# A change to a kernel

A Trainium2 kernel in Tile for eight cores. Each change is traced through the code before it is run; then its result is given, and at the end why.

## The inputs

From the reference program:

~~~python
D_MODEL = 1024
BATCH = 1
SEQ = 512
DEPTH = 1
MEM_LEN = 256
RMS_EPS = 1e-6
SB_HEADS = 16
SB_HEAD_DIM = 64
SB_WIDTH = SB_HEADS * SB_HEAD_DIM
SB_BLOCK = 128
CONV_WIDTH = D_MODEL
CONV_K = 3
IN_COLS = 3 * SB_WIDTH + 3 * CONV_WIDTH + 2 * D_MODEL
IN_SPLITS = (SB_WIDTH, 2 * SB_WIDTH, 3 * SB_WIDTH,
             3 * SB_WIDTH + CONV_WIDTH, 3 * SB_WIDTH + 2 * CONV_WIDTH, 3 * SB_WIDTH + 3 * CONV_WIDTH,
             3 * SB_WIDTH + 3 * CONV_WIDTH + D_MODEL)
XATTN_HEADS = 4
XATTN_HEAD_DIM = D_MODEL // XATTN_HEADS
PEER_HEADS = 8
PEER_N_KEYS = 128
PEER_N_EXPERTS = PEER_N_KEYS * PEER_N_KEYS
PEER_KEY_DIM = 256
PEER_HALF = PEER_KEY_DIM // 2
PEER_TOPK = 16
PEER_TOKEN_CHUNK = 128
kernel_name = "hybrid_sb_shortconv_xmem_peer"
_drawn_inputs = setup_float32
def setup_float32(seed: int = 0) -> dict:
    key = jax.random.key(0)
    ks = jax.random.split(key, 24)
    def w(k, shape, fan_in):
        return jax.random.normal(k, shape, jnp.float32) * (fan_in ** -0.5)
    def gain(k, shape):
        return 1.0 + 0.02 * jax.random.normal(k, shape, jnp.float32)
    L = DEPTH
    return {
        "x": jax.random.normal(ks[0], (BATCH, SEQ, D_MODEL), jnp.float32),
        "mem": jax.random.normal(ks[1], (BATCH, MEM_LEN, D_MODEL), jnp.float32),
        "norm_mix": gain(ks[2], (L, D_MODEL)),
        "w_in": w(ks[3], (L, D_MODEL, IN_COLS), D_MODEL),
        "conv_w": w(ks[4], (L, CONV_K, CONV_WIDTH), CONV_K),
        "w_branch_attn": w(ks[5], (L, SB_WIDTH, D_MODEL), SB_WIDTH),
        "w_branch_conv": w(ks[6], (L, CONV_WIDTH, D_MODEL), CONV_WIDTH),
        "w_out": w(ks[7], (L, D_MODEL, D_MODEL), D_MODEL),
        "norm_xattn": gain(ks[8], (L, D_MODEL)),
        "norm_mem": gain(ks[9], (L, D_MODEL)),
        "xattn_wq": w(ks[10], (L, D_MODEL, XATTN_HEADS * XATTN_HEAD_DIM), D_MODEL),
        "xattn_wk": w(ks[11], (L, D_MODEL, XATTN_HEADS * XATTN_HEAD_DIM), D_MODEL),
        "xattn_wv": w(ks[12], (L, D_MODEL, XATTN_HEADS * XATTN_HEAD_DIM), D_MODEL),
        "xattn_wo": w(ks[13], (L, XATTN_HEADS * XATTN_HEAD_DIM, D_MODEL), XATTN_HEADS * XATTN_HEAD_DIM),
        "norm_ffn": gain(ks[14], (L, D_MODEL)),
        "peer_w_query": w(ks[15], (L, D_MODEL, PEER_HEADS * PEER_KEY_DIM), D_MODEL),
        "peer_sub_keys": w(ks[16], (L, PEER_HEADS, 2, PEER_N_KEYS, PEER_HALF), PEER_HALF),
        "peer_u": w(ks[17], (L, PEER_N_EXPERTS, D_MODEL), D_MODEL),
        "peer_v": w(ks[18], (L, PEER_N_EXPERTS, D_MODEL), PEER_HEADS),
        "norm_final": gain(ks[19], (D_MODEL,)),
    }
def setup_float32(seed=0):
    import zlib
    import numpy as np
    out = dict(_drawn_inputs(seed))
    spreads = {}
    factors = {'norm_xattn': 8.0, 'norm_mem': 6.338, 'norm_final': 8.047, 'norm_ffn': 8.0}
    for name, (base, spread) in spreads.items():
        noise = np.random.default_rng([zlib.crc32(name.encode()), seed]).standard_normal(out[name].shape)
        drawn = base * np.exp(spread * noise) if base else spread * noise
        out[name] = __import__('jax').numpy.asarray(drawn.astype(out[name].dtype))
    for name, factor in factors.items():
        out[name] = (out[name] * factor).astype(out[name].dtype)
    return out
def setup_inputs():
    return {k: jnp.asarray(v).astype(jnp.bfloat16) for k, v in setup_float32(0).items()}
~~~

## The kernel

This version passes the check below. Parts that the changes do not touch are left out, as marked.

~~~python
import math
import concourse.bass as bass
import concourse.tile as tile
from concourse import mybir
from concourse.kernels.custom_comms import mesh
F32 = mybir.dt.float32
F16 = mybir.dt.float16
BF = mybir.dt.bfloat16
I32 = mybir.dt.int32
ACT = mybir.ActivationFunctionType
ALU = mybir.AluOpType
AX = mybir.AxisListType
G = [list(range(8))]
ENG = mybir.EngineType
EIGHT = ("core_a", "core_b", "hbm")
NEG = -30000.0
def input_shard_spec():
    return {
        "conv_w": (None, None, EIGHT),
        "xattn_wk": (None, None, EIGHT),
        "xattn_wv": (None, None, EIGHT),
        "peer_w_query": (None, None, EIGHT),
        "peer_sub_keys": (None, EIGHT, None, None, None),
        "peer_u": (None, EIGHT, None),
        "peer_v": (None, EIGHT, None),
    }
def kernel(tc, ins, outs):
    nc = tc.nc
    out = outs[0][0]
    pid = nc.sync.partition_id()
    pe, dve, act, pool, sp = nc.tensor, nc.vector, nc.scalar, nc.gpsimd, nc.sync
    with tc.sbuf_pool(name="const", bufs=1) as cst, tc.sbuf_pool(name="wbig", bufs=9) as wbig:
        identh = cst.tile([128, 128], F16, name="identh")
        identb = cst.tile([128, 128], BF, name="identb")
        negtri = cst.tile([128, 128], F16, name="negtri")
        negone = cst.tile([128, 128], F16, name="negone")
        onesb = cst.tile([128, 128], BF, name="onesb")
        madd = cst.tile([128, 128], F16, name="madd")
        sel = cst.tile([128, 16], F16, name="sel")
        selK = cst.tile([128, 8, 128], F16, name="selK")
        selB = cst.tile([128, 8, 16], F32, name="selB")
        epst = cst.tile([128, 1], F32, name="epst")
        dve.memset(epst[:], 1e-6)
        ln4 = cst.tile([128, 1], F32, name="ln4")
# ... lines 45 to 58 left out
        gmix_rows = cst.tile([8, 128], BF, name="gmix_rows")
        gmix = cst.tile([128, 8], F32, name="gmix")
        gain_rows = cst.tile([16, 128], BF, name="gain_rows")
        gains = cst.tile([128, 16], F32, name="gains")
        gxat, gffn = gains[:, 0:8], gains[:, 8:16]
        cw_rows = cst.tile([3, 128], BF, name="cw_rows")
        cw = cst.tile([128, 3], F32, name="cw")
        warmt = cst.tile([128, 512], BF, name="warmt")
        dve.memset(warmt[:], 0.0)
        gfin = cst.tile([128, 128], BF, name="gfin")
        k_all = cst.tile([128, 8, 256], F16, name="k_all")
        v_all = cst.tile([128, 8, 256], F16, name="v_all")
        yg = cst.tile([128, 8, 4, 64], F16, name="yg")
        xoT = cst.tile([128, 8, 64], F32, name="xoT")
        h1 = cst.tile([128, 8, 64], F32, name="h1")
        h2 = cst.tile([128, 8, 64], F32, name="h2")
        h2h = cst.tile([128, 4, 8, 16], F16, name="h2h")
        keysT = cst.tile([128, 2, 128], BF, name="keysT")
        xg = [cst.tile([128, 8, 4, 64], F16, name=f"xg{hf}") for hf in range(2)]
        iota_key = cst.tile([128, 2, 128], I32, name="iota_key")
        iota_pq = cst.tile([128, 112], I32, name="iota_pq")
        iota16 = cst.tile([128, 2, 16, 16], F16, name="iota16")
        iotaR = cst.tile([128, 128, 8], F16, name="iotaR")
        def rstd_of(dst, src, parts):
            t = cst.tile([parts, src.shape[-1]], F32, name="rs_ln", tag="rs_ln", bufs=2)
            act.activation(t[:], src, ACT.Ln, bias=epst[0:parts], scale=1.0 / 1024)
            act.activation(dst, t[:], ACT.Exp, scale=-0.5)
        def explog():
            tc.keep_in_program_order(act.preload_act_table_set("natural_log_exp_and_others"))
        SYNC = mybir.DependencyInfo(mybir.DependencyClass.Sync, mybir.DependencyReason.DATA)
        NOSYNC = mybir.DependencyInfo(mybir.DependencyClass.NoSync, mybir.DependencyReason.DATA)
        chain = []
        gate = []
        def chained(dma):
            if len(chain) >= 3:
                tc.add_manual_dep(dma.ins, chain[-3].ins.name, SYNC, reason="shallow load queue")
            while gate:
                tc.add_manual_dep(dma.ins, gate.pop().ins.name, SYNC, reason="exchange first")
            if chain:
                tc.add_manual_dep(dma.ins, chain[-1].ins.name, NOSYNC, reason="in order")
            chain.append(dma)
        def wload(src, name):
            t = wbig.tile([128, 4, 1024], BF, name=name, tag="w8")
            v = src.rearrange("(k p) n -> p k n", p=128)
            for hf in range(2):
                chained(sp.dma_start(out=t[:, 2 * hf:2 * hf + 2], in_=v[:, 2 * hf:2 * hf + 2]))
            return t
        def wload2(w, name):
            return [wload(w[0, 512 * i:512 * i + 512], name + str(i)) for i in range(2)]
        wqry = cst.tile([128, 8, 256], BF, name="wqry")
        def peer(lp, psp, UT, ga, Gr):
            def xgk(k):
                return xg[k // 4][:, :, k % 4, :]
            def gav(e):
                return ga[e // 8][:, e % 8].rearrange("p (t r i) -> p r t i", t=4, r=8)
            qh = lp.tile([128, 2, 512], F16, name="qh")
            lstT = [lp.tile([48, 8, 2, 16], F16, name=f"lstT{p}") for p in range(2)]
            L = [lp.tile([128, 3, 2, 16], F16, name=f"L{p}") for p in range(2)]
            Gs = [lp.tile([128, 8, 16, 32], F16, name=f"Gs{p}") for p in range(2)]
            umm = {}
            qmm = {}
            def query_mm(s, h, kh):
                if kh == 0:
                    qmm[s, h] = psp.tile([128, 8, 32], F32, name="mm", tag="mm", bufs=4)
                for k in range(4 * kh, 4 * kh + 4):
                    pe.matmul(qmm[s, h][:], lhsT=wqry[:, k, 128 * s:128 * s + 128], rhs=xgk(k)[:, :, 32 * h:32 * h + 32],
                              start=(k == 0), stop=(k == 7))
            def query_copy(s, h):
                src = qmm[s, h][:].rearrange("p r (t i) -> p r t i", t=2)
                dst = qh[:, s, 256 * h:256 * h + 256].rearrange("p (t r i) -> p r t i", t=2, r=8)
                if s:
                    dve.tensor_copy(dst, src)
                else:
                    act.copy(dst, src)
            def query(s, h):
                for kh in range(2):
                    query_mm(s, h, kh)
                query_copy(s, h)
            def u_half(e, kh):
                if kh == 0:
                    umm[e] = psp.tile([128, 8, 64], F32, name="mm", tag="mm", bufs=4)
                for k in range(4 * kh, 4 * kh + 4):
                    pe.matmul(umm[e][:], lhsT=UT[:, e, k, :], rhs=xgk(k), start=(k == 0), stop=(k == 7))
            def u_mm(e):
                u_half(e, 0)
                u_half(e, 1)
            def ut_late(e):
                tp = psp.tile([128, 8, 128], BF, name="gp", tag="gp", bufs=2)
                for k in range(8):
                    pe.transpose(tp[:, k], up[e // 4][:, e % 4, 128 * k:128 * k + 128], identb[:])
                act.copy(UT[:, e], tp[:])
            def gelu(e):
                act.activation(gav(e), umm[e][:].rearrange("p r (t i) -> p r t i", t=4), ACT.Gelu_apprx_tanh)
            st = [{}, {}]
            def scores(p):
                sc = psp.tile([128, 2, 2, 128], F32, name="sc", tag="tk", bufs=2)
                for t in range(2):
                    for s in range(2):
                        pe.matmul(sc[:, t, s], lhsT=qh[:, s, 256 * p + 128 * t:256 * p + 128 * t + 128],
                                  rhs=keysT[:, s, :], start=True, stop=True)
                st[p]["sc"] = sc
            def tl(name, shape, dt):
                return lp.tile(shape, dt, name=name, tag=name, bufs=1)
# ... lines 162 to 206 left out
            def gexp(p):
                d = st[p]
                ge = tl("ge", [128, 2, 16], F32)
                act.activation(ge[:], d["dl"][:], ACT.Exp)
                d["ge"] = ge
# ... lines 212 to 237 left out
            def send_lists(p):
                pl = psp.tile([48, 2, 128], F16, name="pl", tag="tk", bufs=2)
                for t in range(2):
                    pe.transpose(pl[:, t], st[p]["lst"][:, t].rearrange("p a b -> p (a b)"), identh[:])
                for t in range(2):
                    act.copy(lstT[p][:, :, t, :], pl[:, t].rearrange("p (r i) -> p r i", r=8))
                mesh.tile_mesh_alltoall_device(tc, L[p][:], lstT[p][:], "R (q k) S t i -> S (R k) q t i", sizes={"k": 16},
                                               replica_groups=G, stream="g")
            AB = {}
            def onehot(c):
                A = lp.tile([128, 128, 8], F16, name="A", tag="A", bufs=2)
                B = lp.tile([128, 128, 8], F16, name="B", tag="B", bufs=2)
                Lf = L[c // 4][:].rearrange("p q t i -> p q (t i)")
                def bc(q):
                    return Lf[:, q, 8 * (c % 4):8 * (c % 4) + 8].unsqueeze(1).to_broadcast([128, 128, 8])
                dve.tensor_tensor(out=B[:], in0=iotaR[:], in1=bc(1), op=ALU.is_equal)
                dve.tensor_tensor(out=A[:], in0=iotaR[:], in1=bc(0), op=ALU.is_equal)
                dve.tensor_tensor(out=A[:], in0=A[:], in1=bc(2), op=ALU.mult)
                AB[c] = A, B
            def gmm(c):
                A, B = AB[c]
                for g in range(2):
                    p = psp.tile([128, 4, 128], F32, name="gp", tag="gp", bufs=2)
                    for l in range(4):
                        pe.matmul(p[:, l], lhsT=B[:, :, 4 * g + l], rhs=A[:, :, 4 * g + l], start=True, stop=True)
                    l0 = 8 * (c % 4) + 4 * g
                    act.copy(Gs[c // 4][:].rearrange("p s i l -> p l (s i)")[:, l0:l0 + 4, :], p[:])
            def send_g(p):
                mesh.tile_mesh_alltoall_device(tc, Gr[p][:], Gs[p][:], "R p S i l -> S p R i l", replica_groups=G, stream="g")
            def gamul(p, e):
                gv = ga[e // 8][:, e % 8, 256 * p:256 * p + 256].rearrange("p (t r i) -> p r t i", t=2, r=8)
                dve.tensor_tensor(out=gv, in0=gv, in1=Gr[p][:, :, e, :].rearrange("p r (t i) -> p r t i", t=2), op=ALU.mult)
            part = [lp.tile([128, 1024], F16, name="part", tag="part", bufs=2) for t in range(4)]
            rcv_all = wbig.tile([128, 4, 1024], F16, name="rcv", tag="w8")
            rcv = [rcv_all[:, t] for t in range(4)]
            fg = [lp.tile([128, 8, 128], BF, name="fg", tag="fg", bufs=2) for t in range(4)]
            def v_half(t, hf, between=None):
                p = psp.tile([128, 512], F32, name="mm", tag="mm", bufs=4)
                for e in range(16):
                    if e == 8 and between:
                        between()
                    pe.matmul(p[:], lhsT=ga[e // 8][:, e % 8, 128 * t:128 * t + 128],
                              rhs=vp[e // 4][:, e % 4, 512 * hf:512 * hf + 512], start=(e == 0), stop=(e == 15))
                if hf:
                    dve.tensor_copy(part[t][:, 512:1024], p[:])
                else:
                    act.copy(part[t][:, 0:512], p[:])
            def v_quarter(c):
                p = psp.tile([128, 256], F32, name="mm", tag="mm", bufs=4)
                for e in range(16):
                    pe.matmul(p[:], lhsT=ga[e // 8][:, e % 8, 384:512], rhs=vp[e // 4][:, e % 4, c:c + 256], start=(e == 0),
                              stop=(e == 15))
                act.copy(part[3][:, c:c + 256], p[:])
            fsum = {}
            def fin(t, hf):
                if hf == 0:
                    fsum[t] = psp.tile([128, 128], F32, name="fs", tag="tk", bufs=2)
                    pe.matmul(fsum[t][:], lhsT=h2h[:, t].rearrange("p k i -> p (k i)"), rhs=identh[:], start=True, stop=False)
                p = fsum[t]
                for k in range(4 * hf, 4 * hf + 4):
                    last = pe.matmul(p[:], lhsT=selK[:, k, :], rhs=rcv[t][:, 128 * k:128 * k + 128], start=False, stop=(k == 7))
                if hf == 0:
                    return
                finmm[t] = last
                fj = lp.tile([128, 128], F32, name="fj", tag="fj", bufs=2)
                ss = lp.tile([128, 1], F32, name="ss", tag="ss", bufs=2)
                act.activation(fj[:], p[:], ACT.Square, accum_out=ss[:])
                fsum[t] = p, ss
            finmm = {}
            def store(t):
                dma = sp.dma_start(out=out[128 * t:128 * t + 128], in_=fg[t][:])
                if t == 2:
                    tc.add_manual_dep(dma.ins, finmm[3].ins.name, SYNC, reason="exchange first")
            def fin2(t):
                p, ss = fsum[t]
                pr = psp.tile([128, 1], F32, name="fr", tag="gp", bufs=2)
                pe.matmul(pr[:], lhsT=selB[:].rearrange("p k i -> p (k i)"), rhs=ss[:], start=True, stop=True)
                frs = lp.tile([128, 1], F32, name="frs", tag="frs", bufs=2)
                rstd_of(frs[:], pr[:], 128)
                fo = lp.tile([128, 128], BF, name="fo", tag="fo", bufs=2)
                dve.scalar_tensor_tensor(out=fo[:], in0=p[:], scalar=frs[:], in1=gfin[:], op0=ALU.mult, op1=ALU.mult)
                if t == 3:
                    for hf, eng in ((0, sp), (1, act)):
                        g = lp.tile([128, 4, 128], BF, name=f"fgl{hf}")
                        mesh.tile_mesh_allgather_device(tc, g[:], fo[64 * hf:64 * hf + 64], "R (k i) d -> S (R i) k d",
                                                        sizes={"k": 4}, replica_groups=G, stream=f"o{hf}")
                        eng.dma_start(out=out[384:512, 512 * hf:512 * hf + 512], in_=g[:])
                    return
                mesh.tile_mesh_allgather_device(tc, fg[t][:], fo[:], "R (k i) d -> S (R i) k d", sizes={"k": 8},
                                                replica_groups=G, stream="o")
                if t != 2:
                    store(t)
            def exchange(t, c0=0, c1=1024):
                mesh.tile_mesh_alltoall_device(tc, rcv[t][:, c0:c1], part[t][:, c0:c1], "R (S i) d -> S (R i) d",
                                               replica_groups=G)
            with tc.manual_schedule(engines={ENG.PE, ENG.Activation, ENG.DVE}):
                for kh in range(2):
                    u_half(0, kh)
                    query_mm(0, 0, kh)
                    query_mm(1, 0, kh)
# ... lines 338 to 405 left out
                for hf in range(2):
                    fin(2, hf)
                fin2(2)
                fin(3, 0)
                fin(3, 1)
                store(2)
                fin2(3)
        with tc.sbuf_pool(name="early", bufs=1) as ep, tc.psum_pool(name="ps_e", bufs=1) as psp:
            def ps(shape, dt=F32):
                return psp.tile(shape, dt, name="ps", tag="ps", bufs=3)
            xt = []
            def xload(eng, i):
                t = ep.tile([128, 1024], BF, name=f"xt{i}", tag="xt", bufs=4)
                eng.dma_start(out=t[:], in_=ins["x"][0, 128 * i:128 * i + 128])
                xt.append(t)
            def gload(i, n):
                dst = gain_rows[8 * i - 8:8 * i] if i else gmix_rows[:]
                tc.keep_in_program_order(act.dma_start(out=dst, in_=ins[n][0].rearrange("(k p) -> k p", p=128)))
# ... lines 424 to 432 left out
            def wcol(name, off, width):
                t = ep.tile([128, 8, width], BF, name=name)
                sp.dma_start(out=t[:], in_=win[:, :, bass.ds(pid * width + off, width)])
                return t
# ... lines 437 to 445 left out
            for i in range(2):
                t = ep.tile([128, 1024], BF, name=f"mt{i}", tag="xt", bufs=4)
                sp.dma_start(out=t[:], in_=ins["mem"][0, 128 * i:128 * i + 128])
                mt.append(t)
            mnT = cst.tile([128, 8, 256], F16, name="mnT")
            gm = ep.tile([128, 8], F32, name="gm")
            gmem_r = ep.tile([128, 8], BF, name="gmem_r")
            sp.dma_start(out=gmem_r[:], in_=ins["norm_mem"][0].rearrange("(p k) -> p k", k=8))
            wk = ep.tile([128, 8, 128], BF, name="wk")
            wv = cst.tile([128, 8, 128], BF, name="wv")
            sp.dma_start(out=wk[:], in_=ins["xattn_wk"][0].rearrange("(p k) n -> p k n", k=8))
            sp.dma_start(out=wv[:], in_=ins["xattn_wv"][0].rearrange("(p k) n -> p k n", k=8))
            xo = ep.tile([64, 1024], BF, name="xo")
            for i in range(4):
                sp.dma_start(out=xo[16 * i:16 * i + 16], in_=ins["x"][0, bass.ds(pid * 16 + 128 * i, 16)])
            wba = wload2(ins["w_branch_attn"], "wba")
            wbc = wload2(ins["w_branch_conv"], "wbc")
            wout = [wload(ins["w_out"][0, 0:512], "wout0")]
            wout1_src = ins["w_out"][0, 512:1024].rearrange("(k p) n -> p k n", p=128)
            wout.append(wbig.tile([128, 4, 1024], BF, name="wout1", tag="w8"))
            def warm(n):
                p = psp.tile([128, 512], F32, name="z4", tag="z4", bufs=1)
                for k in range(n):
                    pe.matmul(p[:], lhsT=onesb[:], rhs=warmt[:], start=True, stop=True)
            xnT = ep.tile([128, 4, 8, 128], F16, name="xnT")
            def norm_trans(xs, dst, g, strided):
                tp = ps([128, 8, 128], F16)
                for k in range(8):
                    src = xs[:].rearrange("t (p k) -> t k p", k=8)[:, k] if strided else xs[:, 128 * k:128 * k + 128]
                    pe.transpose(tp[:, k], src, identh[:])
                dve.tensor_tensor(out=dst, in0=tp[:], in1=g.unsqueeze(2).to_broadcast([128, 8, 128]), op=ALU.mult)
            def proj(w, c0=0):
                p = ps([128, 512])
                for k in range(8):
                    pe.matmul(p[:].rearrange("p (t i) -> p t i", t=4), lhsT=w[:, k, c0:c0 + 128], rhs=xnT[:, :, k, :],
                              start=(k == 0), stop=(k == 7))
                return p
            def proj_into(p, w, t0, t1):
                for k in range(8):
                    pe.matmul(p[:].rearrange("p (t i) -> p t i", t=4)[:, t0:t1], lhsT=w[:, k, :], rhs=xnT[:, t0:t1, k, :],
                              start=(k == 0 and t0 == 0), stop=(k == 7), skip_group_check=True)
            rsa = ep.tile([128, 4], F32, name="rsa")
            rsb = ep.tile([128, 512], F32, name="rsb")
            rsb2 = ep.tile([128, 512], F32, name="rsb2")
            ssa = ep.tile([128, 4], F32, name="ssa")
            onesh = cst.tile([128, 128], F16, name="onesh")
            dve.memset(onesh[:], 1.0)
            def x_sq(i):
                junk = ep.tile([128, 1024], BF, name="junk", tag="junk", bufs=1)
                act.activation(junk[:], xt[i][:], ACT.Square, accum_out=ssa[:, i:i + 1])
            def x_trans(i):
                ta = ps([128, 5, 128], BF)
                tb = psp.tile([128, 3, 128], BF, name="tb", tag=f"z{2 + i % 2}", bufs=1)
                for k in range(8):
                    pe.transpose(ta[:, k] if k < 5 else tb[:, k - 5], xt[i][:, 128 * k:128 * k + 128], identb[:])
                dve.tensor_tensor(out=xnT[:, i, 0:5], in0=ta[:], op=ALU.mult,
                                  in1=gmix[:, 0:5].unsqueeze(2).to_broadcast([128, 5, 128]))
                for k in range(5, 8):
                    act.mul(xnT[:, i, k], tb[:, k - 5], gmix[:, k:k + 1])
            with tc.manual_schedule(engines={ENG.PE, ENG.Activation, ENG.DVE}):
                warm(8)
                x_sq(0)
                x_sq(1)
                tg = ps([128, 8], BF)
                pe.transpose(tg[:], gmix_rows[:], identb[0:8, 0:8])
                dve.tensor_copy(gmix[:], tg[:])
                x_trans(0)
                x_trans(1)
                warm(1)
                pq = psp.tile([128, 512], F32, name="z0", tag="z0", bufs=1)
                pk = psp.tile([128, 512], F32, name="z1", tag="z1", bufs=1)
                x_trans(2)
                proj_into(pq, w_q, 0, 2)
                x_trans(3)
                x_sq(2)
                junk2 = ep.tile([128, 1024], BF, name="junk2")
                dve.tensor_tensor_reduce(out=junk2[:], in0=xt[3][:], in1=xt[3][:], scale=1.0, scalar=0.0, op0=ALU.mult,
                                         op1=ALU.add, accum_out=ssa[:, 3:4])
                proj_into(pq, w_q, 2, 3)
                proj_into(pq, w_q, 3, 4)
                rstd_of(rsa[:], ssa[:], 128)
                prs = ps([128, 4, 128])
                dg = ep.tile([128, 4, 128], F16, name="dg")
                dve.tensor_tensor(out=dg[:], in0=identh[:].unsqueeze(1).to_broadcast([128, 4, 128]), op=ALU.mult,
                                  in1=rsa[:].unsqueeze(2).to_broadcast([128, 4, 128]))
                proj_into(pk, w_k, 0, 4)
                pe.matmul(prs[:], lhsT=onesh[:], rhs=dg[:], start=True, stop=True)
                act.copy(rsb[:], prs[:].rearrange("p t i -> p (t i)"))
                pool.tensor_tensor(out=rsb2[:], in0=rsb[:], in1=rsb[:], op=ALU.mult)
            qz = [ep.tile([128, 512], F16, name=f"qz{h}") for h in range(2)]
            kT = ep.tile([128, 512], F16, name="kT")
            vz = [ep.tile([128, 4, 128], F16, name=f"vz{h}") for h in range(2)]
            for h in range(2):
                pool.memset(qz[h][:], 0.0)
                pool.memset(vz[h][:], 0.0)
            pool.memset(selK[:], 0.0)
            pool.iota(iota_key[:], pattern=[[0, 2], [1, 128]], base=0, channel_multiplier=0)
            pool.iota(iota_pq[:, 0:64], pattern=[[1, 64]], base=0, channel_multiplier=0)
            pool.iota(iota_pq[:, 64:112].rearrange("a (b c) -> a b c", c=4), pattern=[[16, 12], [1, 4]], base=64,
                      channel_multiplier=0)
            pool.iota(iota16[:], pattern=[[0, 2], [0, 16], [1, 16]], base=0, channel_multiplier=0,
                      allow_small_or_imprecise_dtypes=True)
            pool.iota(iotaR[:], pattern=[[1, 128], [0, 8]], base=0, channel_multiplier=0,
                      allow_small_or_imprecise_dtypes=True)
            for k in range(8):
                pool.tensor_copy(selK[:, k, 16 * k:16 * k + 16], sel[:])
            pool.tensor_copy(selB[:], sel[:].unsqueeze(1).to_broadcast([128, 8, 16]))
            a2a1 = ep.tile([128, 8, 4, 64], F16, name="a2a1")
            def a1(item):
                return a2a1[:, :, item, :].rearrange("p s (t i) -> p t s i", t=4)
            def tsi(ap):
                return ap.rearrange("p (t s i) -> p t s i", t=4, s=8)
            spt, wt, eg = {}, {}, {}
            zb = [psp.tile([128, 512], F32, name=f"z{i}", tag=f"z{i}", bufs=1) for i in range(5)]
# ... lines 560 to 565 left out
            def zmm(j, h, first):
                z = zs[j, h]
                pe.matmul(z, lhsT=kT[:, 128 * j:128 * j + 128], rhs=qz[h][:, 128 * j:512], start=first, stop=False,
                          skip_group_check=True)
                pe.matmul(z[:, 0:128], lhsT=identh[:], rhs=madd[:], start=False, stop=True, skip_group_check=True)
            def softplus(j):
                for h in range(2):
                    spt[j, h] = ep.tile([128, 512 - 128 * j], F16, name=f"sp{j}{h}")
                    act.activation(spt[j, h][:], zs[j, h], ACT.Softplus)
            def weights(j):
                def mms(h):
                    z = zs[j, h]
                    for jj in range(3, j, -1):
                        pe.matmul(z[:, 128 * (jj - j):], lhsT=negone[:], rhs=spt[jj, h][:], start=False, stop=False,
                                  skip_group_check=True)
                    pe.matmul(z, lhsT=negtri[:], rhs=spt[j, h][:], start=False, stop=True, skip_group_check=True)
                if j == 2:
                    mms(0)
                for h in range(2):
                    if j == 2 and h == 0:
                        mms(1)
                    elif j != 2:
                        mms(h)
                    wt[j, h] = ep.tile([128, 512 - 128 * j], F16, name=f"w{j}{h}")
                    act.activation(wt[j, h][:], zs[j, h], ACT.Exp)
            with tc.manual_schedule(engines={ENG.PE, ENG.Activation, ENG.DVE}):
                for h in range(2):
                    dve.scalar_tensor_tensor(out=qz[h][64 * h:64 * h + 64], in0=pq[64 * h:64 * h + 64], scalar=0.125,
                                             in1=rsb[64 * h:64 * h + 64], op0=ALU.mult, op1=ALU.mult)
                dve.tensor_tensor(out=kT[:], in0=pk[:], in1=rsb[:], op=ALU.mult)
                pv = ps([128, 4, 128])
                for j in range(4):
                    for k in range(8):
                        pe.matmul(pv[:, j], lhsT=xnT[:, j, k, :], rhs=w_v[:, k, :],
                                  start=(k == 0), stop=(k == 7))
                for h in range(2):
                    dve.tensor_tensor(out=vz[h][:, :, 64 * h:64 * h + 64], in0=pv[:, :, 64 * h:64 * h + 64], op=ALU.mult,
                                      in1=rsa[:].unsqueeze(2).to_broadcast([128, 4, 64]))
                for h in range(2):
                    zmm(1, h, True)
# ... lines 606 to 619 left out
                mss = ep.tile([128, 2], F32, name="mss")
# ... lines 621 to 624 left out
                for b in range(2):
                    eg[b] = ep.tile([128, 512], F32, name="eg", tag="f5", bufs=6)
# ... lines 627 to 629 left out
                mrs = ep.tile([128, 2], F32, name="mrs")
                rstd_of(mrs[:], mss[:], 128)
                pcx = proj(w_cx)
                cx = ep.tile([128, 512], F32, name="cx", tag="f5", bufs=6)
                dve.tensor_tensor(out=cx[:], in0=pcx[:], in1=rsb2[:], op=ALU.mult)
                mxs = [ep.tile([128, 1024], F16, name=f"xs{i}") for i in range(2)]
# ... lines 636 to 638 left out
                u = ep.tile([128, 514], F32, name="u")
# ... lines 640 to 643 left out
                t1 = ep.tile([128, 512], F32, name="t1", tag="f5", bufs=6)
# ... lines 645 to 657 left out
                for j in range(4):
                    for h in range(2):
                        pe.matmul(py[:, 128 * j:512], lhsT=vz[h][:, j, :], rhs=wt[j, h][:], start=(j == 0 and h == 0),
                                  stop=(j == 3 and h == 1))
                gate.append(dve.tensor_copy(a1(0), tsi(py[:])))
                mesh.tile_mesh_alltoall_device(tc, yg[:], a2a1[:], "R p S q l -> S p R q l", replica_groups=G)
                for hf in range(2):
                    chained(sp.dma_start(out=wout[1][:, 2 * hf:2 * hf + 2], in_=wout1_src[:, 2 * hf:2 * hf + 2]))
                wq = wload2(ins["xattn_wq"], "wq")
                px = ps([128, 8, 64], BF)
                for k in range(8):
                    pe.transpose(px[:, k], xo[:, 128 * k:128 * k + 128], identb[0:64, 0:64])
                act.copy(xoT[:], px[:])
                kown = cst.tile([128, 256], F16, name="kown")
                pkm = ps([128, 256])
                for k in range(8):
                    pe.matmul(pkm[:], lhsT=wk[:, k, :], rhs=mnT[:, k, :], start=(k == 0), stop=(k == 7))
                act.copy(kown[:], pkm[:])
                mesh.tile_mesh_allgather_device(tc, k_all[:], kown[:], "R p f -> S p R f", replica_groups=G, stream="kv")
                vown = cst.tile([128, 256], F16, name="vown")
                pvm = ps([128, 2, 128])
                for m in range(2):
                    for k in range(8):
                        pe.matmul(pvm[:, m], lhsT=mnT[:, k, 128 * m:128 * m + 128], rhs=wv[:, k, :], start=(k == 0),
                                  stop=(k == 7))
                act.copy(vown[:].rearrange("p (m c) -> p m c", m=2), pvm[:])
                mesh.tile_mesh_allgather_device(tc, v_all[:], vown[:], "R p f -> S p R f", replica_groups=G, stream="kv")
                warm(1)
                wo = wload2(ins["xattn_wo"], "wo")
                keys = cst.tile([128, 2, 128], BF, name="keys")
                chained(sp.dma_start(out=keys[:], in_=ins["peer_sub_keys"][0, 0].rearrange("c n d -> n c d")))
                up = [wload(ins["peer_u"][0, 0:512], "u0")]
                chained(sp.dma_start(out=wqry[:], in_=ins["peer_w_query"][0].rearrange("(k p) n -> p k n", p=128)))
        with tc.sbuf_pool(name="ut", bufs=1, reuse_waits="tile") as utp:
            UT = utp.tile([128, 16, 8, 128], BF, name="UT")
            with tc.sbuf_pool(name="mid", bufs=1, reuse_waits="tile") as mp, \
                    tc.psum_pool(name="ps_m", bufs=1, reuse_waits="tile") as psp:
                def ps(shape, dt=F32):
                    return psp.tile(shape, dt, name="ps", tag="ps", bufs=5)
                def dense(w, rhs_of):
                    p = [ps([128, 4, 64]) for nh in range(2)]
                    for kq in range(4):
                        for n in range(8):
                            for k in range(2 * kq, 2 * kq + 2):
                                pe.matmul(p[n // 4][:, n % 4], lhsT=w[kq // 2][:, k % 4, 128 * n:128 * n + 128], rhs=rhs_of(k),
                                          start=(n % 4 == 0 and k == 0), stop=(k == 7), skip_group_check=True)
                    return p
                def utrans(*es, on=None):
                    for e in es:
                        tp = psp.tile([128, 8, 128], BF, name="tp", tag="tp", bufs=3)
                        for k in range(8):
                            pe.transpose(tp[:, k], up[e // 4][:, e % 4, 128 * k:128 * k + 128], identb[:])
                        if on is act or (on is None and e % 2):
                            act.copy(UT[:, e], tp[:])
                        else:
                            dve.tensor_copy(UT[:, e], tp[:])
                def rows(hf):
                    return slice(4 * hf, 4 * hf + 4)
                def norm_cols(h, g, dst, between, scale=1.0, bias=0.0):
                    sq = mp.tile([128, 8, 64], BF, name="sq", tag="sq", bufs=2)
                    p = ps([128, 64])
                    for hf in range(2):
                        between(hf)
                        act.activation(sq[:, rows(hf)], h[:, rows(hf)], ACT.Square)
                        for k in range(4 * hf, 4 * hf + 4):
                            pe.matmul(p[:], lhsT=onesb[:], rhs=sq[:, k, :], start=(k == 0), stop=(k == 7))
                        dve.scalar_tensor_tensor(out=dst[:, rows(hf)], in0=h[:, rows(hf)], scalar=scale,
                                                 in1=g[:, rows(hf)].unsqueeze(2).to_broadcast([128, 4, 64]),
                                                 op0=ALU.mult, op1=ALU.mult)
                    rs = mp.tile([128, 64], F32, name="rsc", tag="rsc", bufs=2)
                    t = mp.tile([128, 64], F32, name="rsl", tag="rsl", bufs=2)
                    act.activation(t[:], p[:], ACT.Ln, bias=epst[:], scale=1.0 / 1024)
                    act.activation(rs[:], t[:], ACT.Exp, scale=-0.5, bias=bias)
                    return rs[:].unsqueeze(1).to_broadcast([128, 4, 64])
                def warm(n):
                    p = psp.tile([128, 512], F32, name="tp", tag="tp", bufs=3)
                    for k in range(n):
                        pe.matmul(p[:], lhsT=onesb[:], rhs=warmt[:], start=True, stop=True)
                gat = yg[:, :, 2:4, :]
                def rb(ap):
                    return ap.rearrange("p (r b) l -> p r b l", b=2)
                with tc.manual_schedule(engines={ENG.PE, ENG.Activation, ENG.DVE}):
                    pa = dense(wba, lambda k: yg[:, k, 0, :])
                    pc = dense(wbc, lambda k: yg[:, k, 1, :])
                    ma = mp.tile([128, 8, 64], F32, name="ma", tag="f5", bufs=5)
                    mc = mp.tile([128, 8, 64], F32, name="mc", tag="f5", bufs=5)
                    mg = mp.tile([128, 8, 64], F16, name="mg")
# ... lines 745 to 751 left out
                    def mk_h1(hf):
                        dve.tensor_tensor(out=h1[:, rows(hf)], in0=po[hf][:], in1=xoT[:, rows(hf)], op=ALU.add)
                    xn2 = mp.tile([128, 8, 64], F16, name="xn2")
                    rs2 = norm_cols(h1, gxat, xn2, mk_h1, scale=1.0 / 64, bias=ln4[:])
                    pq2 = dense(wq, lambda k: xn2[:, k, :])
                    qx = mp.tile([128, 8, 64], F16, name="qx")
# ... lines 758 to 765 left out
                    nmx = mp.tile([128, 2], F32, name="nmx")
                    pr = mp.tile([128, 2, 256], F32, name="pr", tag="f5", bufs=5)
                    zsum = mp.tile([128, 2], F32, name="zsum")
                    rz = mp.tile([128, 2], F32, name="rz")
                    prh = mp.tile([128, 2, 256], F16, name="prh")
                    ppt = ps([128, 4, 128], F16)
                    pT = mp.tile([128, 4, 128], F16, name="pT")
# ... lines 773 to 792 left out
                    ox = mp.tile([128, 8, 64], F16, name="ox")
                    act.copy(ox[:, 0:4], pox[0][:])
                    dve.tensor_copy(ox[:, 4:8], pox[1][:])
                    pw = dense(wo, lambda k: ox[:, k, :])
                    def mk_h2(hf):
                        dve.tensor_tensor(out=h2[:, rows(hf)], in0=pw[hf][:], in1=h1[:, rows(hf)], op=ALU.add)
                    xn3 = [mp.tile([128, 4, 64], F16, name=f"xn3{hf}") for hf in range(2)]
                    hg = mp.tile([128, 8, 64], F32, name="hg", tag="f5", bufs=5)
                    warm(4)
                    rs3 = norm_cols(h2, gffn, hg, mk_h2, bias=0.0)
                    pkk = psp.tile([128, 2, 128], BF, name="tp", tag="tp", bufs=3)
                    for c in range(2):
                        pe.transpose(pkk[:, c], keys[:, c], identb[:])
                    act.copy(keysT[:], pkk[:])
                    utrans(0, 1, on=act)
                    for hf in range(2):
                        last = dve.tensor_tensor(out=xn3[hf][:], in0=hg[:, rows(hf)], in1=rs3, op=ALU.mult)
                    gate.append(last)
                    up += [wload(ins["peer_u"][0, 512 * i:512 * i + 512], f"u{i}") for i in range(1, 4)]
                    chained(sp.dma_start(out=gfin[:], in_=ins["norm_final"][:].rearrange("(k d) -> k d", k=8).unsqueeze(1)
                                         .to_broadcast([8, 16, 128])))
                    vp = [wload(ins["peer_v"][0, 512 * i:512 * i + 512], f"v{i}") for i in range(4)]
                    for hf in range(2):
                        mesh.tile_mesh_allgather_device(tc, xg[hf][:], xn3[hf][:], "R p k l -> S p R k l", replica_groups=G,
                                                        stream=f"x{hf}")
                    utrans(2, 3)
                    act.copy(h2h[:].rearrange("p t k i -> p k t i"), h2[:].rearrange("p k (t i) -> p k t i", t=4))
            ga = [wbig.tile([128, 8, 512], F16, name=f"ga{i}", tag="w8") for i in range(2)]
            Gr = [wbig.tile([128, 8, 16, 32], F16, name=f"Gr{i}", tag="w8") for i in range(2)]
            with tc.psum_pool(name="ps_l", bufs=1, reuse_waits="tile") as psl, \
                    tc.sbuf_pool(name="late", bufs=1, reuse_waits="tile") as lp:
                peer(lp, psl, UT, ga, Gr)
~~~

## The check

Each version is built for the chip and then run in the instruction-level simulator with its race detector on. The run must end, and the outputs must be finite and agree with the reference within bounds. A version can fail by a data race, a semaphore race, a deadlock, NaN or inf, wrong values, a read of memory that it has not written, or a refusal by the build. The simulator fills memory that was never written with NaN and refuses most reads of bytes that still belong to an earlier tile. Tile gives a tile its slot at its first write; tiles of one tag take their slots in the order in which the code first writes them, while other ready work may be reordered; a deadlock over slots is found when the kernel is built.

## Change 1, to the kernel above

~~~diff
--- before.py
+++ after.py
@@ -79,6 +79,9 @@
         iota_pq = cst.tile([128, 112], I32, name="iota_pq")
         iota16 = cst.tile([128, 2, 16, 16], F16, name="iota16")
         iotaR = cst.tile([128, 128, 8], F16, name="iotaR")
+        own = cst.tile([128, 16], BF, name="own")
+        pid_v = dve.partition_id()
+        dve.tensor_copy(own[:], identb[:, bass.ds(pid_v * 16, 16)])
         def rstd_of(dst, src, parts):
             t = cst.tile([parts, src.shape[-1]], F32, name="rs_ln", tag="rs_ln", bufs=2)
             act.activation(t[:], src, ACT.Ln, bias=epst[0:parts], scale=1.0 / 1024)
@@ -105,7 +108,7 @@
             return t
         def wload2(w, name):
             return [wload(w[0, 512 * i:512 * i + 512], name + str(i)) for i in range(2)]
-        wqry = cst.tile([128, 8, 256], BF, name="wqry")
+        wqry = [cst.tile([128, 4, 256], BF, name=f"wqry{hf}") for hf in range(2)]
         def peer(lp, psp, UT, ga, Gr):
             def xgk(k):
                 return xg[k // 4][:, :, k % 4, :]
@@ -121,7 +124,7 @@
                 if kh == 0:
                     qmm[s, h] = psp.tile([128, 8, 32], F32, name="mm", tag="mm", bufs=4)
                 for k in range(4 * kh, 4 * kh + 4):
-                    pe.matmul(qmm[s, h][:], lhsT=wqry[:, k, 128 * s:128 * s + 128], rhs=xgk(k)[:, :, 32 * h:32 * h + 32],
+                    pe.matmul(qmm[s, h][:], lhsT=wqry[kh][:, k % 4, 128 * s:128 * s + 128], rhs=xgk(k)[:, :, 32 * h:32 * h + 32],
                               start=(k == 0), stop=(k == 7))
             def query_copy(s, h):
                 src = qmm[s, h][:].rearrange("p r (t i) -> p r t i", t=2)
@@ -302,7 +305,9 @@
                 fj = lp.tile([128, 128], F32, name="fj", tag="fj", bufs=2)
                 ss = lp.tile([128, 1], F32, name="ss", tag="ss", bufs=2)
                 act.activation(fj[:], p[:], ACT.Square, accum_out=ss[:])
-                fsum[t] = p, ss
+                pg = lp.tile([128, 128], F32, name="pg", tag="pg", bufs=2)
+                dve.tensor_tensor(out=pg[:], in0=p[:], in1=gfin[:], op=ALU.mult)
+                fsum[t] = pg, ss
             finmm = {}
             def store(t):
                 dma = sp.dma_start(out=out[128 * t:128 * t + 128], in_=fg[t][:])
@@ -315,7 +320,7 @@
                 frs = lp.tile([128, 1], F32, name="frs", tag="frs", bufs=2)
                 rstd_of(frs[:], pr[:], 128)
                 fo = lp.tile([128, 128], BF, name="fo", tag="fo", bufs=2)
-                dve.scalar_tensor_tensor(out=fo[:], in0=p[:], scalar=frs[:], in1=gfin[:], op0=ALU.mult, op1=ALU.mult)
+                act.mul(fo[:], p[:], frs[:])
                 if t == 3:
                     for hf, eng in ((0, sp), (1, act)):
                         g = lp.tile([128, 4, 128], BF, name=f"fgl{hf}")
@@ -331,10 +336,12 @@
                 mesh.tile_mesh_alltoall_device(tc, rcv[t][:, c0:c1], part[t][:, c0:c1], "R (S i) d -> S (R i) d",
                                                replica_groups=G)
             with tc.manual_schedule(engines={ENG.PE, ENG.Activation, ENG.DVE}):
-                for kh in range(2):
-                    u_half(0, kh)
-                    query_mm(0, 0, kh)
-                    query_mm(1, 0, kh)
+                u_half(0, 0)
+                query_mm(0, 0, 0)
+                query_mm(1, 0, 0)
+                u_half(0, 1)
+                query_mm(0, 0, 1)
+                query_mm(1, 0, 1)
                 query_copy(0, 0)
                 query_copy(1, 0)
                 query(0, 1)
@@ -405,8 +412,8 @@
                 exchange(3, 768, 1024)
                 for hf in range(2):
                     fin(2, hf)
+                fin(3, 0)
                 fin2(2)
-                fin(3, 0)
                 fin(3, 1)
                 store(2)
                 fin2(3)
@@ -455,9 +462,6 @@
             wv = cst.tile([128, 8, 128], BF, name="wv")
             sp.dma_start(out=wk[:], in_=ins["xattn_wk"][0].rearrange("(p k) n -> p k n", k=8))
             sp.dma_start(out=wv[:], in_=ins["xattn_wv"][0].rearrange("(p k) n -> p k n", k=8))
-            xo = ep.tile([64, 1024], BF, name="xo")
-            for i in range(4):
-                sp.dma_start(out=xo[16 * i:16 * i + 16], in_=ins["x"][0, bass.ds(pid * 16 + 128 * i, 16)])
             wba = wload2(ins["w_branch_attn"], "wba")
             wbc = wload2(ins["w_branch_conv"], "wbc")
             wout = [wload(ins["w_out"][0, 0:512], "wout0")]
@@ -504,19 +508,27 @@
                     act.mul(xnT[:, i, k], tb[:, k - 5], gmix[:, k:k + 1])
             with tc.manual_schedule(engines={ENG.PE, ENG.Activation, ENG.DVE}):
                 warm(8)
+                px = psp.tile([128, 8, 64], F32, name="z4", tag="z4", bufs=1)
+                def x_own(i):
+                    for k in range(8):
+                        pe.matmul(px[:, k, 16 * i:16 * i + 16], lhsT=xt[i][:, 128 * k:128 * k + 128], rhs=own[:],
+                                  start=(i == 0 and k == 0), stop=True, skip_group_check=True)
                 x_sq(0)
                 x_sq(1)
                 tg = ps([128, 8], BF)
                 pe.transpose(tg[:], gmix_rows[:], identb[0:8, 0:8])
                 dve.tensor_copy(gmix[:], tg[:])
                 x_trans(0)
+                x_own(0)
                 x_trans(1)
-                warm(1)
+                x_own(1)
                 pq = psp.tile([128, 512], F32, name="z0", tag="z0", bufs=1)
                 pk = psp.tile([128, 512], F32, name="z1", tag="z1", bufs=1)
                 x_trans(2)
+                x_own(2)
                 proj_into(pq, w_q, 0, 2)
                 x_trans(3)
+                x_own(3)
                 x_sq(2)
                 junk2 = ep.tile([128, 1024], BF, name="junk2")
                 dve.tensor_tensor_reduce(out=junk2[:], in0=xt[3][:], in1=xt[3][:], scale=1.0, scalar=0.0, op0=ALU.mult,
@@ -530,13 +542,13 @@
                                   in1=rsa[:].unsqueeze(2).to_broadcast([128, 4, 128]))
                 proj_into(pk, w_k, 0, 4)
                 pe.matmul(prs[:], lhsT=onesh[:], rhs=dg[:], start=True, stop=True)
+                act.copy(xoT[:], px[:])
                 act.copy(rsb[:], prs[:].rearrange("p t i -> p (t i)"))
                 pool.tensor_tensor(out=rsb2[:], in0=rsb[:], in1=rsb[:], op=ALU.mult)
-            qz = [ep.tile([128, 512], F16, name=f"qz{h}") for h in range(2)]
+            qT = ep.tile([128, 512], F16, name="qT")
             kT = ep.tile([128, 512], F16, name="kT")
             vz = [ep.tile([128, 4, 128], F16, name=f"vz{h}") for h in range(2)]
             for h in range(2):
-                pool.memset(qz[h][:], 0.0)
                 pool.memset(vz[h][:], 0.0)
             pool.memset(selK[:], 0.0)
             pool.iota(iota_key[:], pattern=[[0, 2], [1, 128]], base=0, channel_multiplier=0)
@@ -565,7 +577,7 @@
                 zs[2, h] = zb[4][:, 256 * h:256 * h + 256]
             def zmm(j, h, first):
                 z = zs[j, h]
-                pe.matmul(z, lhsT=kT[:, 128 * j:128 * j + 128], rhs=qz[h][:, 128 * j:512], start=first, stop=False,
+                pe.matmul(z, lhsT=kT[64 * h:64 * h + 64, 128 * j:128 * j + 128], rhs=qT[64 * h:64 * h + 64, 128 * j:512], start=first, stop=False,
                           skip_group_check=True)
                 pe.matmul(z[:, 0:128], lhsT=identh[:], rhs=madd[:], start=False, stop=True, skip_group_check=True)
             def softplus(j):
@@ -589,9 +601,7 @@
                     wt[j, h] = ep.tile([128, 512 - 128 * j], F16, name=f"w{j}{h}")
                     act.activation(wt[j, h][:], zs[j, h], ACT.Exp)
             with tc.manual_schedule(engines={ENG.PE, ENG.Activation, ENG.DVE}):
-                for h in range(2):
-                    dve.scalar_tensor_tensor(out=qz[h][64 * h:64 * h + 64], in0=pq[64 * h:64 * h + 64], scalar=0.125,
-                                             in1=rsb[64 * h:64 * h + 64], op0=ALU.mult, op1=ALU.mult)
+                dve.scalar_tensor_tensor(out=qT[:], in0=pq[:], scalar=0.125, in1=rsb[:], op0=ALU.mult, op1=ALU.mult)
                 dve.tensor_tensor(out=kT[:], in0=pk[:], in1=rsb[:], op=ALU.mult)
                 pv = ps([128, 4, 128])
                 for j in range(4):
@@ -664,10 +674,6 @@
                 for hf in range(2):
                     chained(sp.dma_start(out=wout[1][:, 2 * hf:2 * hf + 2], in_=wout1_src[:, 2 * hf:2 * hf + 2]))
                 wq = wload2(ins["xattn_wq"], "wq")
-                px = ps([128, 8, 64], BF)
-                for k in range(8):
-                    pe.transpose(px[:, k], xo[:, 128 * k:128 * k + 128], identb[0:64, 0:64])
-                act.copy(xoT[:], px[:])
                 kown = cst.tile([128, 256], F16, name="kown")
                 pkm = ps([128, 256])
                 for k in range(8):
@@ -687,7 +693,8 @@
                 keys = cst.tile([128, 2, 128], BF, name="keys")
                 chained(sp.dma_start(out=keys[:], in_=ins["peer_sub_keys"][0, 0].rearrange("c n d -> n c d")))
                 up = [wload(ins["peer_u"][0, 0:512], "u0")]
-                chained(sp.dma_start(out=wqry[:], in_=ins["peer_w_query"][0].rearrange("(k p) n -> p k n", p=128)))
+                wqry_src = ins["peer_w_query"][0].rearrange("(k p) n -> p k n", p=128)
+                chained(sp.dma_start(out=wqry[0][:], in_=wqry_src[:, 0:4]))
         with tc.sbuf_pool(name="ut", bufs=1, reuse_waits="tile") as utp:
             UT = utp.tile([128, 16, 8, 128], BF, name="UT")
             with tc.sbuf_pool(name="mid", bufs=1, reuse_waits="tile") as mp, \
@@ -713,17 +720,23 @@
                             dve.tensor_copy(UT[:, e], tp[:])
                 def rows(hf):
                     return slice(4 * hf, 4 * hf + 4)
-                def norm_cols(h, g, dst, between, scale=1.0, bias=0.0):
+                def norm_cols(h, g, dst, between, scale=1.0, bias=0.0, late=False):
                     sq = mp.tile([128, 8, 64], BF, name="sq", tag="sq", bufs=2)
                     p = ps([128, 64])
+                    def gained(hf):
+                        dve.scalar_tensor_tensor(out=dst[:, rows(hf)], in0=h[:, rows(hf)], scalar=scale,
+                                                 in1=g[:, rows(hf)].unsqueeze(2).to_broadcast([128, 4, 64]),
+                                                 op0=ALU.mult, op1=ALU.mult)
                     for hf in range(2):
                         between(hf)
                         act.activation(sq[:, rows(hf)], h[:, rows(hf)], ACT.Square)
                         for k in range(4 * hf, 4 * hf + 4):
                             pe.matmul(p[:], lhsT=onesb[:], rhs=sq[:, k, :], start=(k == 0), stop=(k == 7))
-                        dve.scalar_tensor_tensor(out=dst[:, rows(hf)], in0=h[:, rows(hf)], scalar=scale,
-                                                 in1=g[:, rows(hf)].unsqueeze(2).to_broadcast([128, 4, 64]),
-                                                 op0=ALU.mult, op1=ALU.mult)
+                        if not late:
+                            gained(hf)
+                    if late:
+                        gained(0)
+                        gained(1)
                     rs = mp.tile([128, 64], F32, name="rsc", tag="rsc", bufs=2)
                     t = mp.tile([128, 64], F32, name="rsl", tag="rsl", bufs=2)
                     act.activation(t[:], p[:], ACT.Ln, bias=epst[:], scale=1.0 / 1024)
@@ -799,7 +812,7 @@
                     xn3 = [mp.tile([128, 4, 64], F16, name=f"xn3{hf}") for hf in range(2)]
                     hg = mp.tile([128, 8, 64], F32, name="hg", tag="f5", bufs=5)
                     warm(4)
-                    rs3 = norm_cols(h2, gffn, hg, mk_h2, bias=0.0)
+                    rs3 = norm_cols(h2, gffn, hg, mk_h2, bias=0.0, late=True)
                     pkk = psp.tile([128, 2, 128], BF, name="tp", tag="tp", bufs=3)
                     for c in range(2):
                         pe.transpose(pkk[:, c], keys[:, c], identb[:])
@@ -808,6 +821,7 @@
                     for hf in range(2):
                         last = dve.tensor_tensor(out=xn3[hf][:], in0=hg[:, rows(hf)], in1=rs3, op=ALU.mult)
                     gate.append(last)
+                    chained(sp.dma_start(out=wqry[1][:], in_=wqry_src[:, 4:8]))
                     up += [wload(ins["peer_u"][0, 512 * i:512 * i + 512], f"u{i}") for i in range(1, 4)]
                     chained(sp.dma_start(out=gfin[:], in_=ins["norm_final"][:].rearrange("(k d) -> k d", k=8).unsqueeze(1)
                                          .to_broadcast([8, 16, 128])))
~~~

### Trace

1. The hunks in order.
   - `own` [128,16] BF (32 B) is added, copied by DVE from `identb` at a register offset.
   - `wqry` becomes two [128,4,256] tiles, and `query_mm` indexes `wqry[kh][:, k % 4]`.
   - `fin` writes `pg` (F32, tag `pg`, 2 slots) from PSUM and `gfin`; `fin2` makes `fo` with `act.mul`.
   - The first `kh` loop is unrolled.
   - `fin(3, 0)` moves above `fin2(2)`.
   - `xo` and its four DMAs go. `px` becomes an F32 tile under `z4`, filled by `x_own`; one `warm(1)` goes; the copy to `xoT` moves up.
   - `qz` pair becomes one `qT`; `zmm` contracts 64 partitions.
   - The old `px` transposes go.
   - The `wqry` load is split around the `gate`.
   - `norm_cols` gains `late`.

2. `own`: `identb[:, bass.ds(pid_v * 16, 16)]`. Core 0 takes columns 0..15, core 3 takes 48..63, core 7 takes 112..127, so the slice ends exactly at 128. Offsets are 32 B multiples, element aligned. The register comes from `dve.partition_id()` and the consumer is DVE, so it lives on the right engine. `identb`'s writer is in left-out lines (45 to 58 or 424 to 432); it is not printed, and this point rests on it standing in the former.

3. `x_own(i)`: lhsT is `xt[i][:, 128k:128k+128]` (128 tokens by 128 features, BF), rhs is `own` (128 tokens by 16, BF), out is `px[:, k, 16i:16i+16]`. The result is x of token 128i + 16·pid + j, feature 128k + p. The removed path loaded row `pid * 16 + 128 * i` into `xo` row 16i and transposed it, which gives the same element at the same place. Products with 1 and 0 summed in fp32 are exact.

4. Is the accumulation state right? `px` is 8 × 64 × 4 = 2048 B, one bank. Only i=0, k=0 has `start`. The Trainium skill's page on PSUM says that such a matmul clears the bits of the whole bank on the written quadrants, here all four. Next, i=0, k=1 writes columns 64..79 with bits clear, so it overwrites; i=2, k=3 writes 224..239 for the first time; i=3, k=7 writes 496..511. Each of the 32 blocks is written once, and together they cover all 512 columns. Nothing accumulates on the warm-up data.

5. Slot `z4` has one buffer. First writes in code order begin with `warm(8)`, `px`, then `zb[4]`. The `warm(1)` between them is removed, so no tile asks for the slot while `px` lives. `px` ends at `act.copy(xoT[:], px[:])`, in the same manual block, before any write of `zb[4]`. `x_trans` uses `z2` and `z3`, while `pq` and `pk` use `z0` and `z1`. No cycle appears there.

6. Could the longer life of `xt` stall the loads? `mt0` and `mt1` reuse `xt` slots 0 and 1 and their SP DMAs now also wait for `x_own(0)` and `x_own(1)`. On PE those stand before every `proj_into`, and they need only `xt[0]`, `xt[1]` and `own`. Neither needs a DMA queued behind `mt`. For `x_own(3)` the input is `xt[3]`, whose slot no `mt` takes. The wait ends.

7. `xoT` is read by `mk_h1` only, in printed code; it is written earlier than before. Removing `xo` leaves no printed reader of that name. `pid` still serves `wcol`.

8. `qT` = pq · 0.125 · `rsb`: one PSUM input and one SBUF input, written over all 128 partitions and 512 columns. `kT` is likewise full. In `zmm`, h=0 uses partitions 0..63 of both operands and h=1 uses 64..127. Formerly the other half of `qz[h]` was zero, so the sums agree. The starts 0 and 64 match on both operands, and the output is 128 partitions. No printed line still names `qz`.

9. Two row tiles now exist: do they write one bank at once? `zs[2, h] = zb[4][:, 256 * h:256 * h + 256]` puts both heads of j=2 in one bank. The skill's PSUM page says that writes from different row tiles to one bank × quadrant collide. `zmm(2, 0)` is a 64-row matmul followed by the `identh`/`madd` matmul, which uses all 128 rows. Then comes `zmm(2, 1)` on rows 64..127. The full-array matmul shares row groups with both and sits between them, so the two row tiles are never adjacent. For j=1 the h=0 and h=1 matmuls are separated the same way. The rest of the `zs` map and the other calls are left out; but any pair of `zmm` calls keeps a full-array matmul between, because it is in `zmm` itself. `start=first` still sits on a write of all four quadrants, so bit clearing is unchanged.

10. `wqry`: k=0 takes `wqry[0][:, 0]`, k=3 takes `[0][:, 3]`, k=4 takes `[1][:, 0]`, k=7 takes `[1][:, 3]`. Sources `wqry_src[:, 0:4]` and `[:, 4:8]` match. Both loads are traced before `peer` is called, so the reads get their dependencies. Total bytes stay 4096.

11. Does the moved load close a loop? `gate.append(last)` is followed by the `wqry[1]` load, which pops the gate; `u1` then follows it in chain order. The load waits on a DVE product of `rs3` and on `chain[-3]`. `rs3` depends on `h2` and earlier weights, not on `wqry`. `wqry[1]` has its own constant memory, so it waits for no slot.

12. `norm_cols(late=True)`: DVE order is `mk_h2(0)`, `mk_h2(1)`, `gained(0)`, `gained(1)`. `hg` is complete before the `xn3` products. `act.activation` of squares and the PE sums need only `h`. The first call keeps the old order.

13. `fin`: at hf=1, after the stop matmul, Act squares `p` and DVE writes `pg = p * gfin`, one PSUM and one SBUF input. Both read one bank; the tiles' bank dependencies order them. `gfin` is loaded by a chained DMA traced earlier. `fin2` binds `p` to `pg`, and `act.mul(fo, pg, frs)` with a [128,1] F32 scale has the form of `act.mul(xnT..., gmix[:, k:k + 1])`. The product p·gfin·rstd is the former one with another rounding.

14. Can `pg` or `tk` slots deadlock? `pg(t)` lives from `fin(t, 1)` to `fin2(t)`, like `ss`, which also has two slots, so its rotation demands nothing more. For t=3, `fin(3, 0)` takes a `tk` slot while fs(2) was released by `fin(2, 1)`'s two readers, before `fin2(2)`. `fin(3, 0)` waits for `exchange(3, ...)`, issued earlier and not dependent on `fin2(2)`. `finmm[3]` is set in `fin(3, 1)`, before `store(2)`.

15. Space: `late` grows by 2 × 512 B, `const` by 32 B, and `early` shrinks. The total cannot be formed, as the topk tiles are left out.

16. No fault follows from the printed lines. The riskiest new access is the pair of row tiles into `zb[4]`, closed by the full-array `madd` matmul inside `zmm`. What remains open is where `identb` is written, and the unseen space total. The forecast is a pass.

Verdict before the run: it passes the check (chance of passing: 80 in 100).

### Result

The version failed with a data race.

~~~text
concourse.bass_interp.WorkerRaceCondition: Worker process crashed during simulation: 1 (exit code 1), 2 (exit code 1), 3 (exit code 1), 4 (exit code 1), 5 (exit code 1), 6 (exit code 1), 7 (exit code 1), 8 (exit code 1)
Worker 1 raised bass_rust.PsumBankConflict: PSUM bank conflict (core 0): PE WRITE(z4_407) and the earlier PE WRITE(z4_407) both use PSUM bank 0, partitions 0-31, and nothing orders them: the earlier instruction is PE instruction #294 and engine PE is only synchronized with PE instructions through #212. PSUM collision: two Tensor Engine matmuls from different row tiles (stationary operands at SBUF partitions 0 and 64, tiling mode 64x128) write the same PSUM bank quadrant (partitions 0-127 and 0-127) without ordering. The PE array runs different row tiles of one tiling mode concurrently; on trn2 [cut]
Prior Instruction I-455 :  PE Matmult out=[dt.float32@z4_407_set:[[512, 128], [1, 256]]] in=[dt.float16@qT_381_set+256:[[512, 64], [1, 256]], dt.float16@kT_382_set+256:[[512, 64], [1, 128]]] start_tensor_calc=True stop_tensor_calc=False tile_size=(64, 128) tile_position=(0, 0) ldweights=False  layer=timed_kernel
Current Instruction I-457 :  PE Matmult out=[dt.float32@z4_407_set+256:[[512, 128], [1, 256]]] in=[dt.float16@qT_381_set+33024:[[512, 64], [1, 256]], dt.float16@kT_382_set+33024:[[512, 64], [1, 128]]] start_tensor_calc=False stop_tensor_calc=False tile_size=(64, 128) tile_position=(64, 0) ldweights=False  layer=timed_kernel
Prior Instruction Traceback:
File "kernel.py", line 618, in kernel
zmm(2, h, h == 0)
File "kernel.py", line 580, in zmm
pe.matmul(z, lhsT=kT[64 * h:64 * h + 64, 128 * j:128 * j + 128], rhs=qT[64 * h:64 * h + 64, 128 * j:512], start=first, stop=False,
~~~

## Trying a fix

The message names two PE writes of z4_407. I-455 is `zmm(2, 0)`, with operands at partition 0 and tile_position (0, 0); I-457 is `zmm(2, 1)`, at partition 64 and (64, 0). The 64-partition slices in `zmm` make them row tiles, and `zs[2, h]` puts both heads in `zb[4]`. I-456, the full-array `madd` matmul, separates them, but step 9 is wrong to take that as ordering: PE is synchronized only through #212, the prior write being #294. The cure must use one row tile per bank. The z tiles hold 5 × 512 = 2560 columns, exactly 2 × (512 + 384 + 256 + 128), so j=3 likely fills up the j=1 banks. Contracting j=2 and j=3 over 128 partitions with zero-padded queries covers either head pairing there; j=0 and j=1 keep the slices.

~~~diff
--- before.py
+++ after.py
@@ -547,7 +547,9 @@
                 pool.tensor_tensor(out=rsb2[:], in0=rsb[:], in1=rsb[:], op=ALU.mult)
             qT = ep.tile([128, 512], F16, name="qT")
+            qp = [ep.tile([128, 256], F16, name=f"qp{h}") for h in range(2)]
             kT = ep.tile([128, 512], F16, name="kT")
             vz = [ep.tile([128, 4, 128], F16, name=f"vz{h}") for h in range(2)]
             for h in range(2):
+                pool.memset(qp[h][:], 0.0)
                 pool.memset(vz[h][:], 0.0)
             pool.memset(selK[:], 0.0)
@@ -578,5 +580,10 @@
             def zmm(j, h, first):
                 z = zs[j, h]
-                pe.matmul(z, lhsT=kT[64 * h:64 * h + 64, 128 * j:128 * j + 128], rhs=qT[64 * h:64 * h + 64, 128 * j:512], start=first, stop=False,
+                if j >= 2:
+                    kj, qj = kT[:, 128 * j:128 * j + 128], qp[h][:, 128 * j - 256:256]
+                else:
+                    kj = kT[64 * h:64 * h + 64, 128 * j:128 * j + 128]
+                    qj = qT[64 * h:64 * h + 64, 128 * j:512]
+                pe.matmul(z, lhsT=kj, rhs=qj, start=first, stop=False,
                           skip_group_check=True)
                 pe.matmul(z[:, 0:128], lhsT=identh[:], rhs=madd[:], start=False, stop=True, skip_group_check=True)
@@ -604,4 +611,6 @@
                 dve.scalar_tensor_tensor(out=qT[:], in0=pq[:], scalar=0.125, in1=rsb[:], op0=ALU.mult, op1=ALU.mult)
                 dve.tensor_tensor(out=kT[:], in0=pk[:], in1=rsb[:], op=ALU.mult)
+                for h in range(2):
+                    dve.tensor_copy(qp[h][64 * h:64 * h + 64], qT[64 * h:64 * h + 64, 256:512])
                 pv = ps([128, 4, 128])
                 for j in range(4):
~~~

Both writes of `zb[4]` become full-array matmuls. The padded half adds exact zeros, and `qp` columns 0:256 and 128:256 match `qT` columns 256:512 and 384:512. The pair costs 2 × 512 B; with `qT` that is 2048 B, what the two `qz` tiles took, while `xo` stays gone. The Pool memsets depend on nothing later. The left-out `zs` lines and a fault in the late part, hidden until now, remain the risk. Chance of passing: 82 in 100.

The patched version passed the check.

The run confirms that zero-padded queries for j=2 and j=3 remove the conflict; the patched version was not run on a chip. It cures the fault and gives up the 64-partition contraction for those two. "The cure must use one row tile per bank" is too strong: the rule forbids only unsynchronized access, so real synchronization between the heads' writes would also meet it. Separate banks for the heads would be another way to keep one row tile per bank. That j=3 shares the j=1 banks is a guess at left-out lines; no run tested its padding alone.

## Why change 1 failed

The PSUM page of the Trainium skill decides the case: different row tiles must not access one PSUM bank at the same time, and software has to synchronize them. Tile gives two PE accesses to one bank queue order only, and the check did not accept the `identh`/`madd` matmul between them as an ordering.

Before the change, `qz[h]` was zero-padded to 128 partitions, so both heads' matmuls used the full array.

On a chip the page measured errors or wrong sums for such pairs. Whether the full-array matmul between would separate them was not run.

The trace in hindsight. Step 9 went wrong. It found the exact pair and the rule, then closed it with "The full-array matmul shares row groups with both and sits between them, so the two row tiles are never adjacent." That took an instruction between two row tiles for an ordering. Queue order is what the pair already had, and the rule asks software for synchronization.

The printed code showed the danger: neither `zmm` nor the diff adds a wait or an explicit drain between the heads. Step 16 repeated the closure and named this pair as the riskiest access.

Step 14 names the slot loosely: with two `tk` slots in rotation, fs(3) likely takes the slot that fs(1) held, not that of fs(2). That did not affect the result, and the patched version passed with these lines as the change left them.

To carry over. When a change narrows a matmul's contraction from 128 partitions to row tiles, such as halves starting at 0 and 64, list which outputs of different row tiles share a PSUM bank quadrant, and separate or synchronize those writes. A full-array matmul queued between two such writes is not an ordering that the check accepted.
